# A change to a kernel

A Trainium2 kernel in raw Bass. Each change is traced through the code before it is run; then its result is given, and at the end why.

## The inputs

From the reference program:

~~~python
D_MODEL = 2048
BATCH = 1
SEQ = 512
DEPTH = 1
CHUNK = 64
Q_BLOCK = 128
EPS = 1e-6
ATT_HEADS = 8
ATT_KV_HEADS = 2
HEAD_DIM = 128
ATT_WIDTH = ATT_HEADS * HEAD_DIM
KV_WIDTH = ATT_KV_HEADS * HEAD_DIM
IDX_HEADS = 16
IDX_DIM = 64
INDEX_TOPK = 256
ROPE_THETA = 500000.0
ROPE_FRACTION = 4
SSM_GROUP_CH = 16
SSM_GROUPS = 32
SSM_WIDTH = SSM_GROUPS * SSM_GROUP_CH
SSM_STATE = 64
DT_MIN = 0.001
DT_MAX = 0.1
N_BRANCH = 2
SPLITS = (ATT_WIDTH, KV_WIDTH, KV_WIDTH, ATT_WIDTH,
          IDX_HEADS * IDX_DIM, IDX_DIM, IDX_HEADS,
          SSM_WIDTH, SSM_WIDTH,
          N_BRANCH * D_MODEL)
IN_WIDTH = sum(SPLITS)
kernel_name = "hybrid_dsa_s5_gated_merge"
_drawn_inputs = setup_inputs
def setup_inputs(seed: int = 0) -> dict:
    key = jax.random.key(seed)
    ks = jax.random.split(key, 20)
    f32 = jnp.float32
    def nrm(k, shape, scale):
        return jax.random.normal(k, shape, f32) * scale
    x = jax.random.normal(ks[0], (BATCH, SEQ, D_MODEL), f32)
    offset = jax.random.randint(ks[1], (BATCH, 1), 0, 4096, dtype=jnp.int32)
    positions = offset + jnp.arange(SEQ, dtype=jnp.int32)[None, :]
    g_norm = 1.0 + nrm(ks[2], (DEPTH, D_MODEL), 0.01)
    w_in = nrm(ks[3], (DEPTH, D_MODEL, IN_WIDTH), D_MODEL ** -0.5)
    b_merge = nrm(ks[4], (DEPTH, N_BRANCH * D_MODEL), 0.01)
    a_re = -0.5 + nrm(ks[5], (DEPTH, SSM_GROUPS, SSM_STATE), 0.01)
    a_im = (math.pi * jnp.arange(SSM_STATE, dtype=f32))[None, None, :] + nrm(ks[6], (DEPTH, SSM_GROUPS, SSM_STATE), 0.01)
    log_dt = jax.random.uniform(ks[7], (DEPTH, SSM_GROUPS), f32, math.log(DT_MIN), math.log(DT_MAX))
    ssm_b_re = nrm(ks[8], (DEPTH, SSM_GROUPS, SSM_STATE, SSM_GROUP_CH), (2 * SSM_GROUP_CH) ** -0.5)
    ssm_b_im = nrm(ks[9], (DEPTH, SSM_GROUPS, SSM_STATE, SSM_GROUP_CH), (2 * SSM_GROUP_CH) ** -0.5)
    ssm_c_re = nrm(ks[10], (DEPTH, SSM_GROUPS, SSM_GROUP_CH, SSM_STATE), SSM_STATE ** -0.5)
    ssm_c_im = nrm(ks[11], (DEPTH, SSM_GROUPS, SSM_GROUP_CH, SSM_STATE), SSM_STATE ** -0.5)
    ssm_d = nrm(ks[12], (DEPTH, SSM_GROUPS, SSM_GROUP_CH), 1.0)
    w_glu = nrm(ks[13], (DEPTH, SSM_WIDTH, SSM_WIDTH), SSM_WIDTH ** -0.5)
    b_glu = nrm(ks[14], (DEPTH, SSM_WIDTH), 0.01)
    w_att_out = nrm(ks[15], (DEPTH, ATT_WIDTH, D_MODEL), ATT_WIDTH ** -0.5)
    w_ssm_out = nrm(ks[16], (DEPTH, SSM_WIDTH, D_MODEL), SSM_WIDTH ** -0.5)
    w_out = nrm(ks[17], (DEPTH, D_MODEL, D_MODEL), D_MODEL ** -0.5)
    g_final = 1.0 + nrm(ks[18], (D_MODEL,), 0.01)
    return {"x": x, "positions": positions, "g_norm": g_norm, "w_in": w_in, "b_merge": b_merge,
            "a_re": a_re, "a_im": a_im, "log_dt": log_dt, "ssm_b_re": ssm_b_re, "ssm_b_im": ssm_b_im,
            "ssm_c_re": ssm_c_re, "ssm_c_im": ssm_c_im, "ssm_d": ssm_d, "w_glu": w_glu, "b_glu": b_glu,
            "w_att_out": w_att_out, "w_ssm_out": w_ssm_out, "w_out": w_out, "g_final": g_final}
def setup_inputs(seed=0):
    import zlib
    import numpy as np
    out = dict(_drawn_inputs(seed))
    spreads = {}
    factors = {'g_norm': 8.0,
     'b_merge': 42.529,
     'a_re': 64.0,
     'a_im': 48.168,
     'log_dt': 49.48,
     'ssm_b_re': 64.0,
     'ssm_b_im': 64.0,
     'ssm_c_re': 64.0,
     'ssm_c_im': 64.0,
     'b_glu': 64.0,
     'g_final': 32.297}
    for name, (base, spread) in spreads.items():
        noise = np.random.default_rng([zlib.crc32(name.encode()), seed]).standard_normal(out[name].shape)
        drawn = base * np.exp(spread * noise) if base else spread * noise
        out[name] = __import__('jax').numpy.asarray(drawn.astype(out[name].dtype))
    for name, factor in factors.items():
        out[name] = (out[name] * factor).astype(out[name].dtype)
    return out
~~~

## The kernel

This version passes the check below. Parts that the changes do not touch are left out, as marked.

~~~python
from contextlib import ExitStack
import concourse.bass as bass
import numpy as np
from concourse import mybir
F32 = mybir.dt.float32
F32R = mybir.dt.float32r
I32 = mybir.dt.int32
ALU = mybir.AluOpType
ACT = mybir.ActivationFunctionType
AX_X = mybir.AxisListType.X
P = 128
SEQ = 512
D = 2048
TOK = SEQ // P
KD = D // P
EPS = 1e-6
HEADS, KV_HEADS, HD = 8, 2, 128
ATT_W, KV_W = HEADS * HD, KV_HEADS * HD
IDX_HEADS, IDX_DIM, TOPK, CHUNK = 16, 64, 128, 64
THETA = 500000.0
GROUPS, GCH, STATE = 32, 16, 64
SSM_W = GROUPS * GCH
PAIRS = GROUPS // 2
QUADS = PAIRS // 4
WIDTHS = (ATT_W, KV_W, KV_W, ATT_W, IDX_HEADS * IDX_DIM, IDX_DIM, IDX_HEADS, SSM_W, SSM_W, 2 * D)
COL_Q, COL_K, COL_V, COL_AG, COL_QI, COL_KI, COL_WI, COL_U, COL_SG, COL_MERGE = (
# ... lines 27 to 34 left out
PI = float(np.pi)
INV_2PI = float(1.0 / (2.0 * np.pi))
E_BASE = 32
# ... lines 38 to 42 left out
UNIT0, TILE0 = {}, {}
_u = _t = 0
for _name, _n, _k in SEGMENTS:
    UNIT0[_name], TILE0[_name] = _u, _t
    _u, _t = _u + _n, _t + _n * _k
# ... lines 48 to 53 stand in the diff
        m, e = np.frexp(x)
        part = float(np.ldexp(np.round(m * 4096.0), e - 12))
        parts.append(part)
        x = x - part
    return parts
def constants():
    row = np.arange(P)
    freq = np.zeros((P, 6), np.float32)
    half = HD // 8
# ... lines 63 to 65 left out
    half = IDX_DIM // 8
# ... lines 67 to 74 left out
def hybrid_kernel(nc, x, positions, g_norm, w_in, b_merge, a_re, a_im, log_dt, b_re, b_im, c_re, c_im, d_skip,
                  w_glu, b_glu, w_att_out, w_ssm_out, w_out, g_final, c_cols, c_ident, c_parity, out):
    w_in_v = w_in[0].rearrange("(k p) n -> p k n", p=P)
    w_att_v = w_att_out[0].rearrange("(k p) n -> p k n", p=P)
    w_ssm_v = w_ssm_out[0].rearrange("(k p) n -> p k n", p=P)
    w_glu_v = w_glu[0].rearrange("(k p) n -> p k n", p=P)
# ... lines 81 to 86 stand in the diff
        def region(size):
            at = cursor[0]
            cursor[0] += size
            return at
        def at(name, offset, shape, dt=F32):
            return nc.alloc_sbuf_tensor_at(name, [P] + shape, dt, offset=offset)
        KB = 1024
# ... lines 94 to 97 left out
        w_lo = at("w_lo", w_at, [SLOTS, UNIT], F32R)
        w_hi = at("w_hi", region(8 * KB * SLOTS), [SLOTS, UNIT], F32R)
        uT = at("uT", region(8 * KB), [QUADS, SEQ])
# ... lines 101 to 109 stand in the diff
            size = int(np.prod(shape)) * 4
# ... lines 111 to 116 stand in the diff
        kT = take("kT", [KV_HEADS, SEQ])
# ... lines 118 to 125 stand in the diff
        vT = take("vT", [KV_HEADS, SEQ])
        pos_i = at("pos_i", o[0] - 4 * KB, [SEQ], I32)
        pos_f = at("pos_f", o[0] - 2 * KB, [SEQ])
        assert o[0] <= r1 + 32 * KB
# ... lines 130 to 138 left out
        o[0] = r2 + 16 * KB
        b_raw = take("b_raw", [2, PAIRS, GCH])
        b_bar = at("b_bar", o[0], [2, PAIRS, GCH])
        b_lo = [None, at("b_lo1", o[0] - 2 * KB, [QUADS, P], F32R)]
# ... lines 143 to 149 stand in the diff
        o[0] = r2
        prod = take("prod", [2, SEQ])
        x_ri = take("x_ri", [2, 2, SEQ])
        u_hi, u_lo = take("u_hi", [SEQ], F32R), take("u_lo", [SEQ], F32R)
# ... lines 154 to 169 left out
        assert o[0] <= r3 + 16 * KB
        a_lo = at("a_lo", r3, [HEADS, SEQ], F32R)
        s_hi = at("s_hi", r3, [QUADS, SEQ], F32R)
        s_lo = at("s_lo", r3 + 8 * KB, [QUADS, SEQ], F32R)
# ... lines 174 to 182 stand in the diff
        assert cursor[0] <= nc.sbuf_usable_end, cursor[0]
        nc.alloc_sbuf_tensor("arena", [P, (cursor[0] - nc.sbuf_base) // 4], F32)
        banks = [ctx.enter_context(nc.psum_tensor(f"bank{i}", [P, 512], F32)) for i in range(8)]
        stream_bank, pair_bank, turn_bank, sum_bank = banks[0:2], banks[2:4], banks[4:6], banks[6:8]
        def sem(name):
            return ctx.enter_context(nc.semaphore(name))
        raw_loaded = [sem(f"raw_loaded{i}") for i in range(SLOTS)]
        high_done, split_done = sem("high_done"), sem("split_done")
        tile_done, tile_free = sem("tile_done"), sem("tile_free")
        x_loaded = [sem(f"x_loaded{t}") for t in range(TOK)]
        ident_loaded, consts_loaded, g_loaded, ssm_loaded = (sem(n) for n in ("ident_loaded", "consts_loaded", "g_loaded", "ssm_loaded"))
        rstd_ready = sem("rstd_ready")
        rms_done, h_turned, h_high, h_low = (sem(n) for n in ("rms_done", "h_turned", "h_high", "h_low"))
        h_ready = sem("h_ready")
        v_step, a_step = sem("v_step"), sem("a_step")
        ang_ready, table_done = sem("ang_ready"), sem("table_done")
        kidx_ready = sem("kidx_ready")
        qidx_ready, logit_done, relu_done, acc_done = (sem(n) for n in ("qidx_ready", "logit_done", "relu_done", "acc_done"))
        wv_turned, wv_ready = sem("wv_turned"), sem("wv_ready")
        qk_ready = sem("qk_ready")
        scores_done, masked, exp_done, probs_ready, p_turned, pT_ready, pv_done, att_ready = (
            sem(n) for n in ("scores_done", "masked", "exp_done", "probs_ready", "p_turned", "pT_ready", "pv_done", "att_ready"))
        a_high, a_low = sem("a_high"), sem("a_low")
        par_go, par_done = sem("par_go"), sem("par_done")
        ssm_w_ready, ssm_w_turned, c_w_done = sem("ssm_w_ready"), sem("ssm_w_turned"), sem("c_w_done")
        bu_done, bu_used, x_ready, y_done, y_ready, gelu_done = (
            sem(n) for n in ("bu_done", "bu_used", "x_ready", "y_done", "y_ready", "gelu_done"))
        gate_ready, gate_used = sem("gate_ready"), sem("gate_used")
        s_ready, g_ready, m_high, m_low = sem("s_ready"), sem("g_ready"), sem("m_high"), sem("m_low")
        bank_taken, squares_done, final_done, stored = (sem(n) for n in ("bank_taken", "squares_done", "final_done", "stored"))
        scale_ready, rest_ready, final_rest_done = sem("scale_ready"), sem("rest_ready"), sem("final_rest_done")
        xg_ready = sem("xg_ready")
# ... lines 215 to 220 stand in the diff
                if u >= UNIT0[name]:
                    return TILE0[name] + (u - UNIT0[name] + 1) * k
            return 0
# ... lines 224 to 228 left out
        def units(name):
            n = dict((s, c) for s, c, _ in SEGMENTS)[name]
            return range(UNIT0[name], UNIT0[name] + n)
        LAST_UNIT = UNIT0["out"] + 16
        @block.sync
        def _(sp):
            def raw(slot, k):
                return w_raw[:, slot, :].rearrange("p (k n) -> p k n", k=k)
            def load(u, k, source):
                if u >= SLOTS:
                    sp.wait_ge(tile_done, tiles_through(u - SLOTS))
                sp.dma_start(raw(u % SLOTS, k), source).then_inc(raw_loaded[u % SLOTS], 16)
            def w_in_cols(col):
                return w_in_v[:, :, col:col + P]
            sp.dma_start(xt[:, 0, :], x_v[0]).then_inc(x_loaded[0], 16)
            sp.dma_start(ident[:, :], c_ident).then_inc(ident_loaded, 16)
            sp.dma_start(g_row[:, :], g_norm.to_broadcast([P, D])).then_inc(g_loaded, 16)
            for t in range(1, TOK):
                sp.dma_start(xt[:, t, :], x_v[t]).then_inc(x_loaded[t], 16)
# ... lines 248 to 250 left out
            for dst, src in ((cols[:, :], c_cols), (pos_i[:, :], positions.to_broadcast([P, SEQ]))):
                sp.dma_start(dst, src).then_inc(consts_loaded, 16)
            for i, u in enumerate(units("qidx")):
                load(u, KD, w_in_cols(COL_QI + P * i))
            with nc.allow_non_contiguous_dma(reason="one column per feature tile"):
                sp.dma_start(g_cols[:, 0:32], b_merge[0].rearrange("(c p) -> p c", p=P)).then_inc(ssm_loaded, 16)
                sp.dma_start(g_cols[:, 32:36], b_glu[0].rearrange("(c p) -> p c", p=P)).then_inc(ssm_loaded, 16)
                sp.dma_start(g_cols[:, 36:40], d_skip[0].rearrange("(q g) c -> (g c) q", q=QUADS)).then_inc(ssm_loaded, 16)
            for name, col in (("k", COL_K), ("v", COL_V), ("q", COL_Q), ("attgate", COL_AG), ("u", COL_U)):
                for i, u in enumerate(units(name)):
# ... lines 261 to 269 stand in the diff
            for i, u in enumerate(units("ssmout")):
                load(u, 4, w_ssm_v[:, :, SSM_W * i:SSM_W * (i + 1)])
            for i, u in enumerate(units("merge1")):
                load(u, KD, w_in_cols(COL_MERGE + D + EARLY * P + P * i))
            for half in range(2):
                for c in range(8):
                    load(UNIT0["out"] + 8 * half + c, 2, w_out_v[:, 2 * c:2 * c + 2, half * 1024:half * 1024 + 1024])
                if half == 0:
                    sp.wait_ge(gate_used, 2 * KD)
                    for t in range(TOK):
                        sp.dma_start(res[:, t, :], x_v[t]).then_inc(res_loaded, 16)
                    sp.wait_ge(m_low, KD)
                    sp.dma_start(g_last[:, :], g_final.rearrange("(a d) -> a d", a=1).to_broadcast([P, D])
                                 ).then_inc(gf_loaded, 16)
            for t in range(TOK):
                sp.wait_ge(final_done, t + 1)
                sp.dma_start(out_v[t][:, 0:V_COLS], res[:, t, 0:V_COLS]).then_inc(stored, 16)
                sp.wait_ge(final_rest_done, t + 1)
                sp.dma_start(out_v[t][:, V_COLS:D], res[:, t, V_COLS:D]).then_inc(stored, 16)
# ... lines 289 to 302 left out
        def _(pe):
# ... lines 304 to 353 left out
            product_high_first(stream_bank[0][0:width, :],
                               [(w_hi[:, 0, k * width:(k + 1) * width], w_lo[:, 0, k * width:(k + 1) * width], k)
                                for k in range(KD)], h_hi, h_lo).then_inc(tile_done, 1)
# ... lines 357 to 365 left out
            last.then_inc(wv_turned, 1)
            for i in range(1, 8):
                qi(1 + i, i)
            idx_items = [(b, h) for b in range(1, TOK) for h in range(IDX_HEADS)]
# ... lines 370 to 384 stand in the diff
                unit = project(name, h_hi, h_lo, KD)
                for i in range(count):
                    first = ITEMS_PER_UNIT * done
# ... lines 388 to 390 left out
                    if (name, i) == ("q", 0):
                        pe.wait_ge(wv_ready, 1)
                        pe.wait_ge(tile_free, TILE0["v"] + KV_HEADS)
# ... lines 394 to 397 left out
                        last.then_inc(wv_turned, 1)
# ... lines 399 to 438 left out
            attout = project("attout", [a_hi[:, k, :] for k in range(8)], [a_lo[:, k, :] for k in range(8)], 8)
# ... lines 440 to 463 left out
            def bu_of(j):
# ... lines 465 to 472 left out
                rows = [slice(32 * ((j + p) % 4), 32 * ((j + p) % 4) + 32) for p in (0, 1)]
# ... lines 474 to 498 left out
            for half in range(2):
                for c in range(8):
# ... lines 501 to 523 left out
                    last.then_inc(tile_done, 1)
        @block.scalar
        def _(act):
            count = [0]
            def link(ins):
                count[0] += 1
                ins.then_inc(a_step, 1)
                act.wait_ge(a_step, count[0])
            highs = [0]
            def high_through(u_last):
                for u in range(highs[0], min(u_last + 1, LAST_UNIT)):
                    n_el = KD * (IDX_DIM + IDX_HEADS) if u == 0 else UNIT
                    act.wait_ge(raw_loaded[u % SLOTS], 16 * (u // SLOTS + 1))
                    nc.scalar.activation(w_hi[:, u % SLOTS, 0:n_el], w_raw[:, u % SLOTS, 0:n_el], ACT.Copy).then_inc(high_done, 1)
                highs[0] = max(highs[0], u_last + 1)
            def copy_tile(t, dst, src, func=ACT.Copy, **kw):
# ... lines 540 to 550 stand in the diff
                if t + 1 < TOK:
                    rms_of(t + 1)
                for kq in range(4):
                    n = 4 * t + kq
                    act.wait_ge(h_turned, n + 1)
                    nc.scalar.activation(act_hi[:, 4 * kq:4 * kq + 4, t * P:(t + 1) * P],
                                         banks[n % 8][:, :].rearrange("p (k n) -> p k n", k=4), ACT.Copy).then_inc(h_high, 1)
                if t >= 1:
                    high_through(t - 1)
            act.wait_ge(tile_done, 1)
            nc.scalar.activation(k_raw[0:IDX_DIM, :], stream_bank[0][0:IDX_DIM, :], ACT.Copy).then_inc(kidx_raw, 1)
            nc.scalar.activation(w_idxT[IDX_DIM:IDX_DIM + IDX_HEADS, :], stream_bank[0][IDX_DIM:IDX_DIM + IDX_HEADS, :],
                                 ACT.Copy).then_inc(tile_free, 1)
            for w in range(2):
# ... lines 565 to 571 stand in the diff
            act.wait_ge(wv_turned, 1)
            nc.scalar.activation(w_idx[:, :, :].rearrange("p t h -> p (t h)"), turn_bank[0][:, 0:TOK * IDX_HEADS], ACT.Copy,
                                 scale=IDX_HEADS ** -0.5).then_inc(wv_ready, 1)
# ... lines 575 to 579 left out
            with nc.allow_non_contiguous_dma(reason="one column per pair of groups"):
                for g in range(2):
                    rows = slice(STATE * g, STATE * g + STATE)
                    act.dma_start(par[rows, 0, :], a_re[0].rearrange("(j g) p -> g p j", g=2)[g]).then_inc(par_loaded, 16)
                    act.dma_start(par[rows, 1, :], a_im[0].rearrange("(j g) p -> g p j", g=2)[g]).then_inc(par_loaded, 16)
# ... lines 585 to 587 left out
            for dst in [kT[:, i, :] for i in range(2)] + [vT[:, i, :] for i in range(2)] + [qT[:, i, :] for i in range(8)]:
                for item in range(ITEMS_PER_UNIT):
# ... lines 590 to 595 left out
                    nc.scalar.activation(relu[:, n % 2, 0:(b + 1) * P], pair_bank[n % 2][:, 0:(b + 1) * P], ACT.Relu,
                                         scale=IDX_DIM ** -0.5).then_inc(relu_done, 1)
# ... lines 598 to 600 left out
                if t == TILE0["q"]:
                    act.wait_ge(wv_turned, 2)
# ... lines 603 to 607 left out
            def attention_step(s):
                if s < len(items):
# ... lines 610 to 612 left out
                    nc.scalar.activation(probs[:, s % 3, 0:(b + 1) * P], probs[:, s % 3, 0:(b + 1) * P], ACT.Exp,
                                         bias=small[:, 64 + s:65 + s], scale=HD ** -0.5, accum_out=small[:, 96 + s:97 + s]
                                         ).then_inc(exp_done, 1)
                if 2 <= s < len(items) + 2:
                    i = s - 2
                    b, h = items[i]
                    act.wait_ge(p_turned, i + 1)
                    if i >= 2:
# ... lines 621 to 630 stand in the diff
                copy_tile(t, gate_a[:, i, :], stream_bank[t % 2][:, :], ACT.Silu)
                high_through(UNIT0["attgate"] + i + 2)
                if i == 2:
                    act.wait_ge(par_loaded, 6 * 16)
                    nc.scalar.activation(par[:, 3, :], par[:, 2, :], ACT.Exp).then_inc(par_done, 1)
                    act.wait_ge(par_go, 2)
# ... lines 637 to 648 stand in the diff
                    for h in range(HEADS):
# ... lines 650 to 655 stand in the diff
            for r, src in enumerate((b_re, b_im)):
                for g in range(2):
                    act.dma_start(b_raw[STATE * g:STATE * g + STATE, r, :, :],
                                  src[0].rearrange("(j g) p c -> g p j c", g=2)[g]).then_inc(bc_loaded, 16)
            for r, src in enumerate((c_re, c_im)):
                for g in range(2):
                    act.dma_start(c_nat[:, r, :, STATE * g:STATE * g + STATE],
                                  src[0].rearrange("(q g) c p -> (g c) q p", q=QUADS)).then_inc(bc_loaded, 16)
# ... lines 664 to 672 stand in the diff
                    nc.scalar.activation(c_w[:, 1, :, :].rearrange("p q n -> p (q n)"), turn_bank[1][:, :], ACT.Copy, scale=-1.0
                                         ).then_inc(c_w_done, 1)
            def gelu(q):
                act.wait_ge(y_ready, q + 1)
# ... lines 677 to 691 stand in the diff
                if j >= 2:
                    act.wait_ge(gate_used, j - 1)
                if j == 0:
                    act.wait_ge(ssm_loaded, 3 * 16)
                act.wait_ge(tile_done, t + 1)
                nc.scalar.activation(gate[:, j % 2, :], stream_bank[t % 2][:, :], ACT.Sigmoid, bias=g_cols[:, j:j + 1]
                                     ).then_inc(tile_free, 1)
# ... lines 699 to 706 stand in the diff
            act.wait_ge(x_ready, PAIRS)
            for i in range(QUADS):
                t = TILE0["ssmgate"] + i
# ... lines 710 to 716 left out
            def merge1_gate(j):
                act.wait_ge(gate_used, KD + j - 1)
                t = merge1_tile(j)
                copy_tile(t, gate[:, j % 2, :], stream_bank[t % 2][:, :], ACT.Sigmoid, bias=g_cols[:, 16 + j:17 + j])
            def high_of_merge(k):
                act.wait_ge(gate_used, KD + k + 1)
                nc.scalar.activation((s_hi if k < QUADS else act_hi)[:, k, :], ya[:, k, :], ACT.Copy).then_inc(m_high, 1)
# ... lines 724 to 737 left out
            act.wait_ge(tile_done, TILE0["out"])
# ... lines 739 to 747 left out
            for half in range(2):
                high_through(LAST_UNIT - 1 if half == 1 else UNIT0["out"] + 9)
                for t in range(TOK):
                    for c in range(2):
                        act.wait_ge(bank_taken, n + 1)
                        col = 160 + 4 * t + 2 * half + c
                        lo = half * 1024 + c * 512
                        link(nc.scalar.activation(ya[:, 0, :], res[:, t, lo:lo + 512], ACT.Square, accum_out=small[:, col:col + 1]))
# ... lines 756 to 762 stand in the diff
            scale_rest(TOK - 1)
        @block.vector
        def _(dve):
            v = nc.vector
            count = [0]
            def link(ins):
                count[0] += 1
                ins.then_inc(v_step, 1)
                dve.wait_ge(v_step, count[0])
            lows = [0]
            def low_through(u_last):
                for u in range(lows[0], min(u_last + 1, LAST_UNIT)):
                    n_el = KD * (IDX_DIM + IDX_HEADS) if u == 0 else UNIT
                    dve.wait_ge(high_done, u + 1)
                    v.tensor_tensor(w_lo[:, u % SLOTS, 0:n_el], w_raw[:, u % SLOTS, 0:n_el],
                                    w_hi[:, u % SLOTS, 0:n_el].bitcast(F32), ALU.subtract).then_inc(split_done, 1)
                lows[0] = max(lows[0], u_last + 1)
# ... lines 780 to 788 left out
            def rotate(buf, table, partner, n_rows=P, col0=0):
                n_cols = buf.shape[-1]
                t = tmp[0:n_rows, 0:n_cols]
                link(v.stream_shuffle(t, buf, partner))
# ... lines 793 to 800 stand in the diff
                    dve.wait_ge(h_high, n + 1)
                    part = (slice(None), slice(4 * kq, 4 * kq + 4), slice(t * P, (t + 1) * P))
                    v.tensor_tensor(act_lo[part], banks[n % 8][:, :].rearrange("p (k n) -> p k n", k=4),
                                    act_hi[part].bitcast(F32), ALU.subtract).then_inc(h_low, 1)
            def norm(t):
                dve.wait_ge(rms_done, t + 1)
                v.reciprocal(small[:, 4 + t:5 + t], small[:, 8 + t:9 + t]).then_inc(rstd_ready, 1)
# ... lines 808 to 811 left out
                else:
                    dve.wait_ge(xg_ready, t)
                    v.tensor_scalar(xt[:, t, :], xg[:, t - 1, :], small[:, 4 + t:5 + t], None, ALU.mult).then_inc(h_ready, 1)
# ... lines 815 to 827 left out
            for w in range(2):
                if w == 1:
                    dve.wait_ge(table_done, 2)
                link(v.tensor_scalar(ang[:, 0, :], pos_f[:, :], cols[:, 2 - 2 * w:3 - 2 * w], None, ALU.mult))
                reduce_angle(ang[:, 0, :], tmp[:, :])
                v.scalar_tensor_tensor(ang[:, 1, :], ang[:, 0, :], -1.0, ang[:, 0, :], ALU.mult, ALU.max).then_inc(ang_ready, 1)
# ... lines 834 to 837 left out
            head_partner = [(q + 16) % 32 for q in range(32)]
            dve.wait_ge(kidx_raw, 1)
            dve.wait_ge(table_done, 2)
# ... lines 841 to 849 stand in the diff
                link(rotate(raw, rot_idx, idx_partner, P, P))
                low_through(UNIT0["qidx"] + i + 2)
                for h in (2 * i, 2 * i + 1):
# ... lines 853 to 863 left out
            def add_item(n):
# ... lines 865 to 869 left out
                else:
                    ins = v.scalar_tensor_tensor(scores[b], r, w, scores[b], ALU.mult, ALU.add)
# ... lines 872 to 911 left out
            def tt(o_, a_, b_, op):
                link(v.tensor_tensor(o_, a_, b_, op))
# ... lines 914 to 935 left out
            rotors = [(p_(COS), p_(SIN))] + [(rot[:, 0, l, :], rot[:, 1, l, :]) for l in range(8)]
            for (c_, s_), (c2, s2) in zip(rotors, rotors[1:]):
                tt(p_(T1), c_, c_, ALU.mult)
                tt(p_(T2), s_, s_, ALU.mult)
# ... lines 940 to 945 stand in the diff
                if s < len(items):
                    b, h = items[s]
                    dve.wait_ge(scores_done, s + 1)
                    if s >= 3:
                        dve.wait_ge(p_turned, s - 2)
                    v.tensor_tensor_reduce(probs[:, s % 3, 0:(b + 1) * P], pair_bank[s % 2][:, 0:(b + 1) * P], biases[b], 1.0,
                                           REPLACED, ALU.add, ALU.max, small[:, 32 + s:33 + s]).then_inc(masked, 1)
# ... lines 953 to 958 stand in the diff
                    dve.wait_ge(exp_done, i + 1)
                    link(v.reciprocal(small[:, 128 + i:129 + i], small[:, 96 + i:97 + i]))
                    pr = probs[:, i % 3, 0:(b + 1) * P]
                    v.tensor_scalar(pr, pr, small[:, 128 + i:129 + i], None, ALU.mult).then_inc(probs_ready, 1)
                if s >= 3:
# ... lines 964 to 966 left out
                    if b == 0:
                        dve.wait_ge(tile_free, TILE0["attgate"] + h + 1)
                    ga = gate_a[:, h, b * P:(b + 1) * P]
                    v.tensor_tensor(ga, sum_bank[i % 2][:, 0:P], ga, ALU.mult).then_inc(att_ready, 1)
                if s in low_after:
                    low_through(low_after[s])
            for h in range(HEADS):
# ... lines 974 to 981 stand in the diff
                tt(b_bar[:, r, :, :], b_raw[:, r, :, :], spread(p_(CR), GCH), ALU.mult)
                tt(t_b, b_raw[:, 1 - r, :, :], spread(p_(CI), GCH), ALU.mult)
                tt(b_bar[:, r, :, :], b_bar[:, r, :, :], t_b, op)
            for r in range(2):
# ... lines 986 to 1012 stand in the diff
                v.scalar_tensor_tensor(uT[:, q, :], uT[:, q, :], g_cols[:, 36 + q:37 + q], sum_bank[q % 2][:, :],
                                       ALU.mult, ALU.add).then_inc(y_ready, 1)
            def mark(ins):
# ... lines 1016 to 1030 stand in the diff
            low_through(UNIT0["merge0"] + 1)
            dve.wait_ge(tile_done, TILE0["merge0"])
            for r in range(2):
# ... lines 1034 to 1086 stand in the diff
            low_through(UNIT0["ssmgate"] + 2)
            y_of_quad(QUADS - 1)
            def split_s(k, ready):
                link(v.tensor_copy(s_hi[:, k, :], uT[:, k, :]))
                v.tensor_tensor(s_lo[:, k, :], uT[:, k, :], s_hi[:, k, :].bitcast(F32), ALU.subtract).then_inc(ready, 1)
# ... lines 1092 to 1095 left out
            for n_, seg, gate_ in ((0, "ssmgate", gate_s), (1, "glu", gate_glu)):
                for k in range(QUADS):
                    dve.wait_ge(tile_free, TILE0[seg] + k + 1)
# ... lines 1099 to 1157 left out
~~~

## The check

Each version is built for the chip and then run in the instruction-level simulator with its race detector on. The run must end, and the outputs must be finite and agree with the reference within bounds. A version can fail by a data race, a semaphore race, a deadlock, NaN or inf, wrong values, a read of memory that it has not written, or a refusal by the build. The simulator fills memory that was never written with NaN and refuses most reads of bytes that still belong to an earlier tile.

## Change 1, to the kernel above

~~~diff
--- before.py
+++ after.py
@@ -48,6 +48,8 @@
 ITEMS_PER_UNIT = 4
 ATT_STEPS = {("attgate", 6): range(0, 5), ("attgate", 7): range(5, 10),
              ("u", 0): range(10, 18), ("u", 1): range(18, 27), ("u", 2): range(27, 35)}
+E_LEVELS = range(5, 9)
+E_POINTS = {("u", 3): range(35, 40), ("attout", 0): range(40, 48), ("attout", 1): range(48, 56), ("attout", 2): range(56, 65)}
 def split12(x):
     parts = []
     for _ in range(3):
@@ -81,6 +83,7 @@
     w_out_v = w_out[0].rearrange("(k p) n -> p k n", p=P)
     x_v = x[0].rearrange("(t p) d -> t p d", p=P)
     out_v = out[0].rearrange("(t p) d -> t p d", p=P)
+    e_dram = nc.dram_tensor("e_tables", (PAIRS, P, 2, SEQ), F32).ap()
     with ExitStack() as ctx:
         base = -(-nc.sbuf_base // 32) * 32
         cursor = [base]
@@ -101,9 +104,12 @@
         ident = at("ident", region(KB // 2), [P])
         cols = at("cols", region(32), [6])
         g_cols = at("g_cols", region(160), [40])
-        small = at("small", region(KB), [256])
+        small = at("small", region(960), [240])
         par = at("par", region(18 * 64), [18, PAIRS])
-        rot = at("rot", region(KB), [2, 8, PAIRS])
+        rot_at = region(KB)
+        rot = at("rot", rot_at, [2, 8, PAIRS])
+        w_idx = at("w_idx", rot_at, [TOK, IDX_HEADS])
+        cursor[0] = -(-cursor[0] // 128) * 128
         r1 = region(32 * KB)
         o = [r1]
         def take(name, shape, dt=F32):
@@ -111,6 +117,9 @@
             here = o[0]
             o[0] += size
             return at(name, here, shape, dt)
+        e_base = at("e_base", r1 + 18 * KB, [2, PAIRS, E_BASE])
+        e_prod = at("e_prod", r1 + 22 * KB, [2, SEQ // 2])
+        e_temp = at("e_temp", r1 + 22 * KB, [2, PAIRS, E_BASE // 2])
         rot_idx = take("rot_idx", [2, SEQ])
         rot_head = take("rot_head", [2, SEQ])
         kidx_hi = take("kidx_hi", [SEQ], F32R)
@@ -118,8 +127,7 @@
         w_idxT = at("w_idxT", o[0], [SEQ])
         v_tok = take("v_tok", [TOK, KV_W])
         tmp = take("tmp", [SEQ])
-        kidx_lo = take("kidx_lo", [SEQ], F32R)
-        w_idx = take("w_idx", [TOK, IDX_HEADS])
+        kidx_lo = take("kidx_lo", [2, SEQ], F32R)
         relu = at("relu", o[0], [2, SEQ])
         k_raw = at("k_raw", o[0], [SEQ])
         pT = take("pT", [2, SEQ])
@@ -143,7 +151,6 @@
         b_hi = take("b_hi", [2, QUADS, P], F32R)
         c_w = at("c_w", o[0], [2, QUADS, P])
         b_blk = take("b_blk", [2, QUADS, 4, 2, GCH])
-        e_base = at("e_base", o[0], [2, PAIRS, E_BASE])
         c_nat = take("c_nat", [2, QUADS, P])
         parity = take("parity", [P])
         assert o[0] <= r2 + 32 * KB
@@ -174,9 +181,9 @@
         o[0] = r3
         e_tab = take("e_tab", [2, 2, SEQ])
         prod2 = take("prod2", [2, SEQ])
-        e_prod = take("e_prod", [2, SEQ // 2])
         b_lo[0] = take("b_lo0", [QUADS, P], F32R)
         r4 = region(4 * KB)
+        e_made = [at("e_made0", r1 + 28 * KB, [2, SEQ]), at("e_made1", r4, [2, SEQ])]
         gate = at("gate", r4, [2, SEQ])
         ang = at("ang", r4, [2, SEQ])
         q_raw = at("q_raw", r4, [2, SEQ])
@@ -215,6 +222,7 @@
         res_loaded, gf_loaded, bank_done = sem("res_loaded"), sem("gf_loaded"), sem("bank_done")
         kidx_raw, nmax_ready, bc_loaded, par_loaded = (sem(n) for n in ("kidx_raw", "nmax_ready", "bc_loaded", "par_loaded"))
         b_split, u_high, u_low, e_grown, e_scaled = (sem(n) for n in ("b_split", "u_high", "u_low", "e_grown", "e_scaled"))
+        e_stored, e_loaded = ([sem(f"{n}{i}") for i in range(2)] for n in ("e_stored", "e_loaded"))
         block = ctx.enter_context(nc.Block())
         def tiles_through(u):
             for name, n, k in reversed(SEGMENTS):
@@ -261,9 +269,21 @@
                     load(u, KD, w_in_cols(col + P * i))
             for i, u in enumerate(units("attout")):
                 load(u, 8, w_att_v[:, :, 2 * P * i:2 * P * (i + 1)])
-            for name, col in (("merge0", COL_MERGE), ("ssmgate", COL_SG)):
-                for i, u in enumerate(units(name)):
-                    load(u, KD, w_in_cols(col + P * i))
+            def load_e(j):
+                if j >= 2:
+                    sp.wait_ge(x_ready, j - 1)
+                else:
+                    sp.wait_ge(tile_done, TILE0["merge0"])
+                sp.dma_start(e_tab[:, j % 2, :, :], e_dram[j]).then_inc(e_loaded[j % 2], 16)
+            for stored_ in e_stored:
+                sp.wait_ge(stored_, 16 * PAIRS // 2)
+            for n, u in enumerate([*units("merge0"), *units("ssmgate")]):
+                load(u, KD, w_in_cols(COL_MERGE + P * n if n < KD else COL_SG + P * (n - KD)))
+                if n == 2:
+                    load_e(0)
+                    load_e(1)
+                if 4 <= n < PAIRS + 2:
+                    load_e(n - 2)
             load(UNIT0["glu"], 4, w_glu_v)
             for i, u in enumerate(units("merge1_first")):
                 load(u, KD, w_in_cols(COL_MERGE + D + P * i))
@@ -370,15 +390,14 @@
             def indexer_item(n):
                 b, h = idx_items[n]
                 if n == 0:
-                    pe.wait_ge(kidx_ready, 2)
+                    pe.wait_ge(kidx_ready, 4)
                 if b == 1 and h % 2 == 0:
                     pe.wait_ge(qidx_ready, h // 2 + 1)
                 if n >= 2:
                     pe.wait_ge(relu_done, n - 1)
-                rows = slice(IDX_DIM * (h % 2), IDX_DIM * (h % 2) + IDX_DIM)
                 q, keys = q_parts(h)[:, (b - 1) * P:b * P], slice(0, (b + 1) * P)
                 nc.tensor.matmul(pair_bank[n % 2][:, keys], q, kidx_hi[:, keys], start=True, stop=False)
-                nc.tensor.matmul(pair_bank[n % 2][:, keys], q[rows], kidx_lo[rows, keys], start=False, stop=True
+                nc.tensor.matmul(pair_bank[n % 2][:, keys], q, kidx_lo[:, h % 2, keys], start=False, stop=True
                                  ).then_inc(logit_done, 1)
             done = 0
             for name, count in (("k", 2), ("v", 2), ("q", 8)):
@@ -540,11 +559,11 @@
                 act.wait_ge(tile_done, t + 1)
                 nc.scalar.activation(dst, src, func, **kw).then_inc(tile_free, 1)
             act.wait_ge(par_go, 1)
-            link(nc.scalar.activation(small[:, 252:253], small[:, 250:251], ACT.Sqrt))
+            link(nc.scalar.activation(small[:, 238:239], small[:, 236:237], ACT.Sqrt))
             def rms_of(t):
                 act.wait_ge(x_loaded[t], 16)
                 link(nc.scalar.activation(square[:, :], xt[:, t, :], ACT.Square, accum_out=small[:, t:t + 1]))
-                nc.scalar.activation(small[:, 8 + t:9 + t], small[:, t:t + 1], ACT.Sqrt, bias=small[:, 250:251], scale=1.0 / D
+                nc.scalar.activation(small[:, 8 + t:9 + t], small[:, t:t + 1], ACT.Sqrt, bias=small[:, 236:237], scale=1.0 / D
                                      ).then_inc(rms_done, 1)
             rms_of(0)
             for t in range(TOK):
@@ -565,7 +584,7 @@
                 table = (rot_idx, rot_head)[w]
                 act.wait_ge(ang_ready, w + 1)
                 nc.scalar.activation(table[:, 1, :], ang[:, 0, :], ACT.Sin, scale=cols[:, 3 - 2 * w:4 - 2 * w]).then_inc(table_done, 1)
-                nc.scalar.activation(table[:, 0, :], ang[:, 1, :], ACT.Sin, scale=-1.0, bias=small[:, 251:252]).then_inc(table_done, 1)
+                nc.scalar.activation(table[:, 0, :], ang[:, 1, :], ACT.Sin, scale=-1.0, bias=small[:, 237:238]).then_inc(table_done, 1)
             act.wait_ge(table_done, 4)
             copy_tile(1, q_raw[:, 0, 0:SEQ - P], stream_bank[1][:, 0:SEQ - P])
             high_through(3)
@@ -621,10 +640,21 @@
                         act.wait_ge(pv_done, i - 1)
                     nc.scalar.activation(pT[:, i % 2, 0:(b + 1) * P], turn_bank[i % 2][:, 0:(b + 1) * P], ACT.Copy
                                          ).then_inc(pT_ready, 1)
+            def e_point(n):
+                if n % len(E_LEVELS) == 0 and n:
+                    j = n // len(E_LEVELS) - 1
+                    act.wait_ge(e_grown, 5 * (j + 1))
+                    act.dma_start(e_dram[j], e_made[j % 2][:, :, :]).then_inc(e_stored[j % 2], 16)
+                if n < len(E_LEVELS) * PAIRS:
+                    j, l = n // len(E_LEVELS), E_LEVELS[n % len(E_LEVELS)]
+                    act.wait_ge(e_grown, n + j + 1)
+                    nc.scalar.activation(e_prod[:, :, 0:2 ** l], e_made[j % 2][:, :, 0:2 ** l], ACT.Copy, scale=rot[:, 1, l - 1, j:j + 1]
+                                         ).then_inc(e_scaled, 1)
             for i in range(HEADS):
                 steps = ATT_STEPS.get(("attgate", i), ())
                 for s in steps:
                     attention_step(s)
+                    e_point(s)
                     if s == steps[3 * len(steps) // 4]:
                         high_through(UNIT0["attgate"] + i + 2)
                 t = TILE0["attgate"] + i
@@ -637,12 +667,13 @@
                     nc.scalar.activation(par[:, 5, :], par[:, 4, :], ACT.Exp).then_inc(par_done, 1)
                     act.wait_ge(par_go, 3)
                     nc.scalar.activation(par[:, 9, :], par[:, 8, :], ACT.Sin).then_inc(par_done, 1)
-                    nc.scalar.activation(par[:, 11, :], par[:, 10, :], ACT.Sin, scale=-1.0, bias=small[:, 251:252]
+                    nc.scalar.activation(par[:, 11, :], par[:, 10, :], ACT.Sin, scale=-1.0, bias=small[:, 237:238]
                                          ).then_inc(par_done, 1)
             for i in range(QUADS):
                 steps = ATT_STEPS.get(("u", i), ())
                 for s in steps:
                     attention_step(s)
+                    e_point(s)
                     if s == steps[3 * len(steps) // 4]:
                         high_through(UNIT0["u"] + i + 2)
                 if i == QUADS - 1:
@@ -650,6 +681,8 @@
                         act.wait_ge(att_ready, 24 + h + 1)
                         nc.scalar.activation(a_hi[:, h, :], gate_a[:, h, :], ACT.Copy).then_inc(a_high, 1)
                     high_through(UNIT0["u"] + i + 2)
+                    for n in E_POINTS["u", i]:
+                        e_point(n)
                 t = TILE0["u"] + i
                 copy_tile(t, uT[:, i, :], stream_bank[t % 2][:, :])
             act.wait_ge(a_low, HEADS)
@@ -664,9 +697,14 @@
             act.dma_start(parity[:, :], c_parity).then_inc(bc_loaded, 16)
             for i in range(16):
                 t = TILE0["attout"] + i
+                if i == 14:
+                    for stored_ in e_stored:
+                        act.wait_ge(stored_, 16 * PAIRS // 2)
                 copy_tile(t, ya[:, i, :], stream_bank[t % 2][:, :])
                 if i % 2 == 0:
                     high_through(UNIT0["attout"] + i // 2 + 2)
+                    for n in E_POINTS.get(("attout", i // 2), ()):
+                        e_point(n)
                 if i == 11:
                     act.wait_ge(ssm_w_turned, 1)
                     nc.scalar.activation(c_w[:, 0, :, :].rearrange("p q n -> p (q n)"), turn_bank[0][:, :], ACT.Copy)
@@ -677,15 +715,8 @@
                 nc.scalar.activation(uT[:, q, :], uT[:, q, :], ACT.Gelu_apprx_tanh).then_inc(gelu_done, 1)
             def u_high_part(q):
                 nc.scalar.activation(u_hi[:, :], uT[:, q, :], ACT.Copy).then_inc(u_high, 1)
-            def e_scale(j):
-                for i in range(4):
-                    n = E_BASE << i
-                    act.wait_ge(e_grown, 5 * j + i + 1)
-                    nc.scalar.activation(e_prod[:, :, 0:n], e_tab[:, j % 2, :, 0:n], ACT.Copy, scale=rot[:, 1, 4 + i, j:j + 1]
-                                         ).then_inc(e_scaled, 1)
             act.wait_ge(tile_done, TILE0["merge0"])
             u_high_part(0)
-            e_scale(0)
             for j in range(KD):
                 t = TILE0["merge0"] + j
                 high_through(UNIT0["merge0"] + j + 2)
@@ -699,8 +730,6 @@
                 if j % 4 == 3 and j + 1 < PAIRS:
                     act.wait_ge(bu_done, j + 1)
                     u_high_part((j + 1) // 4)
-                if j + 1 < PAIRS:
-                    e_scale(j + 1)
                 if j >= 6 and (j - 6) % 4 == 0:
                     gelu((j - 6) // 4)
             high_through(UNIT0["ssmgate"] + 2)
@@ -756,7 +785,7 @@
                         n += 1
                     if half == 1:
                         link(nc.scalar.activation(ya[:, 1, 0:4], small[:, 160 + 4 * t:164 + 4 * t], ACT.Copy, accum_out=small[:, 180 + t:181 + t]))
-                        nc.scalar.activation(small[:, 184 + t:185 + t], small[:, 180 + t:181 + t], ACT.Sqrt, bias=small[:, 250:251],
+                        nc.scalar.activation(small[:, 184 + t:185 + t], small[:, 180 + t:181 + t], ACT.Sqrt, bias=small[:, 236:237],
                                              scale=1.0 / D).then_inc(squares_done, 1)
                         if t:
                             scale_rest(t - 1)
@@ -793,8 +822,8 @@
                 link(v.tensor_tensor(t, t, table[0:n_rows, 1, col0:col0 + n_cols], ALU.mult))
                 link(v.tensor_tensor(buf, buf, table[0:n_rows, 0, col0:col0 + n_cols], ALU.mult))
                 return v.tensor_tensor(buf, buf, t, ALU.add)
-            link(v.memset(small[:, 250:251], EPS))
-            v.memset(small[:, 251:252], PI / 2).then_inc(par_go, 1)
+            link(v.memset(small[:, 236:237], EPS))
+            v.memset(small[:, 237:238], PI / 2).then_inc(par_go, 1)
             def low_of_h(t):
                 for kq in range(4):
                     n = 4 * t + kq
@@ -841,9 +870,10 @@
             link(rotate(k_raw[0:IDX_DIM, :], rot_idx, idx_partner, IDX_DIM))
             for rows in (slice(0, IDX_DIM), slice(IDX_DIM, P)):
                 link(v.tensor_copy(kidx_hi[rows, :], k_raw[0:IDX_DIM, :]))
-            for rows in (slice(0, IDX_DIM), slice(IDX_DIM, P)):
-                v.tensor_tensor(kidx_lo[rows, :], k_raw[0:IDX_DIM, :], kidx_hi[0:IDX_DIM, :].bitcast(F32), ALU.subtract
+            for half, rows in enumerate((slice(0, IDX_DIM), slice(IDX_DIM, P))):
+                v.tensor_tensor(kidx_lo[rows, half, :], k_raw[0:IDX_DIM, :], kidx_hi[0:IDX_DIM, :].bitcast(F32), ALU.subtract
                                 ).then_inc(kidx_ready, 1)
+                v.memset(kidx_lo[rows, 1 - half, :].bitcast(F32), 0.0).then_inc(kidx_ready, 1)
             for i in range(8):
                 dve.wait_ge(tile_free, TILE0["qidx"] + i + 1)
                 raw = q_raw[:, i % 2, 0:SEQ - P]
@@ -940,6 +970,36 @@
                 tt(c2, p_(T1), p_(T2), ALU.subtract)
                 link(v.scalar_tensor_tensor(s2, c_, 2.0, s_, ALU.mult, ALU.mult))
             low_through(UNIT0["attgate"] + 6)
+            def spread(col, n_):
+                return col.unsqueeze(2).to_broadcast([P, PAIRS, n_])
+            link(v.memset(e_base[:, 0, :, 0:1], 1.0))
+            link(v.memset(e_base[:, 1, :, 0:1], 0.0))
+            for l in range(5):
+                n_ = 2 ** l
+                er, ei = e_base[:, 0, :, 0:n_], e_base[:, 1, :, 0:n_]
+                rr, ri = spread(rotors[l][0], n_), spread(rotors[l][1], n_)
+                ta, tb = e_temp[:, 0, :, 0:n_], e_temp[:, 1, :, 0:n_]
+                tt(ta, er, rr, ALU.mult)
+                tt(tb, ei, ri, ALU.mult)
+                tt(e_base[:, 0, :, n_:2 * n_], ta, tb, ALU.subtract)
+                tt(ta, er, ri, ALU.mult)
+                tt(tb, ei, rr, ALU.mult)
+                tt(e_base[:, 1, :, n_:2 * n_], ta, tb, ALU.add)
+            dve.wait_ge(wv_turned, 2)
+            def e_point(n):
+                if n:
+                    j, l = (n - 1) // len(E_LEVELS), E_LEVELS[(n - 1) % len(E_LEVELS)]
+                    n_, rr = 2 ** l, rotors[l][0][:, j:j + 1]
+                    er, ei = e_made[j % 2][:, 0, :], e_made[j % 2][:, 1, :]
+                    dve.wait_ge(e_scaled, n)
+                    v.scalar_tensor_tensor(er[:, n_:2 * n_], er[:, 0:n_], rr, e_prod[:, 1, 0:n_], ALU.mult, ALU.subtract)
+                    v.scalar_tensor_tensor(ei[:, n_:2 * n_], ei[:, 0:n_], rr, e_prod[:, 0, 0:n_], ALU.mult, ALU.add
+                                           ).then_inc(e_grown, 1)
+                if n % len(E_LEVELS) == 0 and n < len(E_LEVELS) * PAIRS:
+                    j = n // len(E_LEVELS)
+                    if j >= 2:
+                        dve.wait_ge(e_stored[j % 2], 16 * (j // 2))
+                    v.tensor_copy(e_made[j % 2][:, :, 0:E_BASE], e_base[:, :, j, :]).then_inc(e_grown, 1)
             low_after = {1: 28, 4: 29, 9: 30, 17: 31, 25: 32, 34: 33}
             items = [(b, h) for b in range(TOK) for h in range(HEADS)]
             for s in range(len(items) + 3):
@@ -953,6 +1013,7 @@
                     dve.wait_ge(masked, s + 1)
                     v.tensor_scalar(small[:, 64 + s:65 + s], small[:, 32 + s:33 + s], -(HD ** -0.5), None, ALU.mult
                                     ).then_inc(nmax_ready, 1)
+                e_point(s)
                 if 1 <= s <= len(items):
                     i = s - 1
                     b, h = items[i]
@@ -974,8 +1035,11 @@
                 dve.wait_ge(a_high, h + 1)
                 v.tensor_tensor(a_lo[:, h, :], gate_a[:, h, :], a_hi[:, h, :].bitcast(F32), ALU.subtract).then_inc(a_low, 1)
             low_through(UNIT0["u"] + 5)
-            def spread(col, n_):
-                return col.unsqueeze(2).to_broadcast([P, PAIRS, n_])
+            for n in E_POINTS["u", 3]:
+                e_point(n)
+            low_through(UNIT0["attout"] + 2)
+            for n in E_POINTS["attout", 0]:
+                e_point(n)
             dve.wait_ge(bc_loaded, 9 * 16)
             t_b = b_blk[:, 0, :, :, 0:1, :].rearrange("p q a b c -> p (q a b) c")
             for r, op in ((0, ALU.subtract), (1, ALU.add)):
@@ -986,27 +1050,17 @@
                 for g in range(2):
                     dst = b_blk[:, r, :, :, g:g + 1, :].rearrange("p q a b c -> p (q a b) c")
                     link(v.tensor_scalar(dst, b_bar[:, r, :, :], cols[:, 4 + g:5 + g], None, ALU.mult))
-            low_through(UNIT0["attout"] + 2)
             par_b = parity[:, :].unsqueeze(1).to_broadcast([P, QUADS, P])
             link(v.tensor_tensor(c_nat[:, 0, :, :], c_nat[:, 0, :, :], par_b, ALU.mult))
             v.tensor_tensor(c_nat[:, 1, :, :], c_nat[:, 1, :, :], par_b, ALU.mult).then_inc(ssm_w_ready, 1)
+            for i in (1, 2):
+                low_through(UNIT0["attout"] + i + 2)
+                for n in E_POINTS["attout", i]:
+                    e_point(n)
             low_through(UNIT0["attout"] + 7)
             dve.wait_ge(ssm_w_turned, 1)
             for r in range(2):
                 link(v.tensor_copy(b_hi[:, r, :, :].rearrange("p q n -> p (q n)"), pair_bank[r][:, :]))
-            link(v.memset(e_base[:, 0, :, 0:1], 1.0))
-            link(v.memset(e_base[:, 1, :, 0:1], 0.0))
-            for l in range(5):
-                n_ = 2 ** l
-                er, ei = e_base[:, 0, :, 0:n_], e_base[:, 1, :, 0:n_]
-                rr, ri = spread(rotors[l][0], n_), spread(rotors[l][1], n_)
-                ta, tb = b_raw[:, 0, :, 0:n_], b_raw[:, 1, :, 0:n_]
-                tt(ta, er, rr, ALU.mult)
-                tt(tb, ei, ri, ALU.mult)
-                tt(e_base[:, 0, :, n_:2 * n_], ta, tb, ALU.subtract)
-                tt(ta, er, ri, ALU.mult)
-                tt(tb, ei, rr, ALU.mult)
-                tt(e_base[:, 1, :, n_:2 * n_], ta, tb, ALU.add)
             def y_of_quad(q):
                 dve.wait_ge(ssm_loaded, 3 * 16)
                 dve.wait_ge(y_done, 4 * q + 4)
@@ -1016,15 +1070,6 @@
                 count[0] += 1
                 ins.then_inc(v_step, 1)
                 return count[0]
-            def e_start(j):
-                v.tensor_copy(e_tab[:, j % 2, :, 0:E_BASE], e_base[:, :, j, :]).then_inc(e_grown, 1)
-            def e_double(j, l):
-                n_, rr = 2 ** l, rotors[l][0][:, j:j + 1]
-                er, ei = e_tab[:, j % 2, 0, :], e_tab[:, j % 2, 1, :]
-                dve.wait_ge(e_scaled, 4 * j + l - 4)
-                v.scalar_tensor_tensor(er[:, n_:2 * n_], er[:, 0:n_], rr, e_prod[:, 1, 0:n_], ALU.mult, ALU.subtract)
-                v.scalar_tensor_tensor(ei[:, n_:2 * n_], ei[:, 0:n_], rr, e_prod[:, 0, 0:n_], ALU.mult, ALU.add
-                                       ).then_inc(e_grown, 1)
             def u_low_part(q):
                 dve.wait_ge(u_high, q + 1)
                 v.tensor_tensor(u_lo[:, :], uT[:, q, :], u_hi[:, :].bitcast(F32), ALU.subtract).then_inc(u_low, 1)
@@ -1034,53 +1079,41 @@
                 v.tensor_tensor(b_lo[r][:, :, :].rearrange("p q n -> p (q n)"), pair_bank[r][:, :],
                                 b_hi[:, r, :, :].rearrange("p q n -> p (q n)").bitcast(F32), ALU.subtract).then_inc(b_split, 1)
             u_low_part(0)
-            e_start(0)
-            for l in range(5, 9):
-                e_double(0, l)
             p0, p1, p2, p3 = prod[:, 0, :], prod[:, 1, :], prod2[:, 0, :], prod2[:, 1, :]
             zr, zi = p0, p2
             for j in range(PAIRS):
                 er, ei = e_tab[:, j % 2, 0, :], e_tab[:, j % 2, 1, :]
                 br, bi = (pair_bank, turn_bank)[j % 2][0][:, :], (pair_bank, turn_bank)[j % 2][1][:, :]
-                nxt = j + 1 < PAIRS
-                dve.wait_ge(e_grown, 5 * (j + 1))
+                dve.wait_ge(e_loaded[j % 2], 16 * (j // 2 + 1))
                 dve.wait_ge(bu_done, j + 1)
                 v.tensor_tensor(p0, br, er, ALU.mult)
                 v.tensor_tensor(p1, bi, ei, ALU.mult)
                 v.tensor_tensor(p2, bi, er, ALU.mult)
                 v.tensor_tensor(p3, br, ei, ALU.mult).then_inc(bu_used, 1)
                 low_through(UNIT0["merge0"] + j + 2)
-                if nxt:
-                    e_start(j + 1)
-                if nxt and j % 4 == 3:
+                if j + 1 < PAIRS and j % 4 == 3:
                     u_low_part((j + 1) // 4)
                 dve.wait_ge(bu_used, j + 1)
                 v.tensor_tensor(zr, p0, p1, ALU.add)
                 a = mark(v.tensor_tensor(zi, p2, p3, ALU.subtract))
                 dve.wait_ge(tile_free, TILE0["merge0"] + j + 1)
                 v.tensor_tensor(ya[:, j, :], ya[:, j, :], gate[:, j % 2, :], ALU.mult).then_inc(gate_used, 1)
-                if nxt:
-                    e_double(j + 1, 5)
                 dve.wait_ge(v_step, a)
                 mag = p_(MAG)[:, j:j + 1].to_broadcast([P, SEQ])
-                v.tensor_tensor_scan(zr, mag, zr, 0.0, ALU.mult, ALU.add)
-                a = mark(v.tensor_tensor_scan(zi, mag, zi, 0.0, ALU.mult, ALU.add))
-                if nxt:
-                    e_double(j + 1, 6)
+                a = mark(v.tensor_tensor_scan(zr, mag, zr, 0.0, ALU.mult, ALU.add))
+                b = mark(v.tensor_tensor_scan(zi, mag, zi, 0.0, ALU.mult, ALU.add))
                 dve.wait_ge(v_step, a)
                 v.tensor_tensor(p1, zr, er, ALU.mult)
-                v.tensor_tensor(p3, zi, ei, ALU.mult)
+                dve.wait_ge(v_step, b)
+                a = mark(v.tensor_tensor(p3, zi, ei, ALU.mult))
                 v.tensor_tensor(p0, zr, ei, ALU.mult)
-                a = mark(v.tensor_tensor(p2, zi, er, ALU.mult))
-                if nxt:
-                    e_double(j + 1, 7)
-                dve.wait_ge(v_step, a)
+                b = mark(v.tensor_tensor(p2, zi, er, ALU.mult))
                 if j >= 2:
                     dve.wait_ge(y_done, j - 1)
+                dve.wait_ge(v_step, a)
                 v.tensor_tensor(x_ri[:, j % 2, 0, :], p1, p3, ALU.subtract)
+                dve.wait_ge(v_step, b)
                 v.tensor_tensor(x_ri[:, j % 2, 1, :], p0, p2, ALU.add).then_inc(x_ready, 1)
-                if nxt:
-                    e_double(j + 1, 8)
                 if j >= 5 and j % 4 == 1:
                     y_of_quad(j // 4 - 1)
                 dve.wait_ge(x_ready, j + 1)
~~~

### Trace

**1. Hunks in order.**
- Adds `E_LEVELS` 5..8, `E_POINTS` and the DRAM scratch `e_dram` (16, 128, 2, 512).
- `small` goes from 256 to 240 columns. `w_idx` moves onto `rot`'s bytes. The cursor is rounded to 128.
- `e_base`, `e_prod` and `e_temp` go into r1. `kidx_lo` doubles. `e_made` is at r1+28K and at r4. `b_lo0` moves down.
- New semaphores `e_stored`, `e_loaded`.
- SP merges two load loops and adds `load_e`.
- PE indexer: full-height second matmul, `kidx_ready` 4.
- - ACT: constants at columns 236 and 237, the first `Sqrt`'s output at 238; `e_point` replaces `e_scale`.
- DVE: `kidx_lo` zero halves, early `e_base`, `e_point`, and a pair loop without doublings.

**2. Bytes of r1.** In KiB: `rot_idx` 0-4, `rot_head` 4-8, `kidx_hi` 8-10, `kT` 10-14, `v_tok` (with `w_idxT`) 14-18, `tmp` 18-20, `kidx_lo` 20-24, `relu`/`pT` 24-28, `vT` 28-32. The assert `o[0] <= r1 + 32 * KB` holds with equality. `e_base` is 2·16·32·4 = 4096 bytes, 18-22, over `tmp` and the first half of `kidx_lo`. `e_prod` and `e_temp` are 2 KiB each, 22-24. `e_made0` is 28-32, over `vT`.

**3. Does PE still read `kidx_lo` or `vT` when DVE overwrites them?** The `e_base` build follows the rotors. Indexer products feed `relu`, whose sums are DVE's `add_item` calls; their call sites are left out, but the scores must be finished before the masks that attention uses. `vT` is read by the transposes that end in `wv_turned`; `dve.wait_ge(wv_turned, 2)` stands before the first `e_point`, so `e_made0` is safe. `tmp` is DVE's own scratch, and DVE has waited for its earlier uses of it.

**4. `w_idx` over `rot`.** ACT writes it before `wv_ready`; `add_item` reads it on DVE. `rot` is first written in the rotor loop, later on DVE. `e_point` on ACT reads `rot[:, 1, l - 1, j:j + 1]` only after `e_grown`, behind linked rotor writes. `rotors[l]` is `rot` level l-1, so l = 5 gives 4, as before.

**5. Indexer values.** For h even, `kidx_lo[:, 0]` holds the low part in rows 0-63; rows 64-127 are zeroed by the half = 1 trip (1 - half = 0). For h odd, `[:, 1]` is the mirror. The full-height product therefore equals the old half-height one. Four increments, and `pe.wait_ge(kidx_ready, 4)`. The zeros go through an F32 view into bytes PE reads as F32R; zero is exact in both. The Trainium skill does not say whether a build objects.

**6. `e_point` counts.** After DVE's point n, `e_grown` is n doublings plus n//4+1 starts.
- n = 0: start, 1; ACT waits 0+0+1.
- n = 1: 2; ACT waits 2.
- n = 4: doubling 4 makes 5; ACT's store waits 5·1, then its scaling waits 4+1+1 = 6, which the start of j = 1 gives.
- n = 35: j = 8, 44 on both sides.
- n = 64: the store of j = 15 waits 80 = 64+16.

DVE at n needs `e_scaled` n, which ACT's point n-1 supplies. `e_prod` is rewritten at n only after doubling n was counted. The start of j = 2 (n = 8) waits `e_stored[0] >= 16`; store 0 was issued at ACT's n = 4. Each parity has one store in flight, so partial DMA increments cannot mix.

**7. Can the attention pipeline cycle?** DVE step s issues the mask and `nmax_ready`, then `e_point(s)`, then waits for `exp_done` of s-1. ACT step s needs `nmax_ready` s first, then `p_turned` of s-2, whose probs DVE made in step s-1; only then `e_point(s)`. ACT leans on DVE's same step, DVE on ACT's earlier one. `low_after` follows `e_point` on DVE: s = 4 needs unit 29, rounded by ACT at s = 3; s = 34 needs 33, done at s = 33. No cycle shows; PE's step lines are left out.

**8. The remaining points.** Points 35..39: ACT runs `high_through(UNIT0["u"] + 5)` before them, DVE the matching `low_through`. Points 40..47: ACT at attout i = 0 after `high_through(attout + 2)`; DVE's `low_through(attout + 2)` now precedes them, and `ssm_w_ready` already followed that call. Points 48..55 pair with `attout + 3` at i = 2, and 56..64 with `attout + 4` at i = 4. Tile 4 needs unit attout+2, already split. Matched.

**9. ACT writes `ya` during attout.** `ya`'s placement is left out. The added wait at i == 14, together with 28 KiB = 14·2 KiB, suggests r1. Then rows 9-11 lie on `e_base` and `e_prod`, written after ACT's point 64 at i = 4, which waited for all 80 growths. Rows 14-15 lie on `e_made0`, written after both `e_stored` reach 16·8 = 128. `gate`, on `e_made1`, is written later still.

**10. SP order.** SP waits 128 on both `e_stored` before merge0. The stores need weights only through attout+4, loaded earlier. ACT's first demand for merge0 is at i = 12, after its last store was issued. At n = 2 SP loads merge0+2, then `load_e(0)` waits for attout's last tile; ACT at i = 14 needs only merge0+1. At n = 4, `load_e(2)` waits `x_ready` 1, pair 0, which needs merge0+2. At n = 17, `load_e(15)` waits 14; DVE's j = 15 asks for merge0+17, already loaded. Columns: n = 16 gives `COL_SG`.

**11. `e_tab` hazards.** `a_lo` shares r3; `tile_done` at merge0 proves its reads finished. For j = 2 the load waits `x_ready` 1, past all pair 0 reads. DVE waits `16 * (j // 2 + 1)`: 16 for j = 0, 1, 32 for j = 2, 128 for j = 15. Parity loads never overlap, since j+2 waits on a pair that consumed j. The DRAM read follows full store completion, as the Trainium skill's DMA page demands. `b_lo0`, at r3+12K, is written after merge0's `tile_done`.

**12. The pair loop without doublings.** The removed `e_double` calls sat between dependent DVE operations. Now `a` marks the scan of zr and `b` the scan of zi; p1 waits for a, p3 for b. p0 = zr·ei runs in place after p1 has read zr. The subtraction waits for p3's mark, which lies behind p1 in the strict queue; the addition waits for p2's mark, behind p0. Two `v_step` increments may be outstanding, but both come from DVE in FIFO order, so no other increment can meet the first wait.

**13. Space and columns.** `small` falls by 64 bytes and rounding adds at most 96; 192+960 is already a multiple of 128, so with a 128-aligned base nothing is added. Printed columns reach 238. Left-out uses above 239 cannot be seen.

**14. Weighing.** No fault was reached. The riskiest new access is `e_made0` on `vT` and, apparently, on `ya`'s last rows; `dve.wait_ge(wv_turned, 2)` and the i == 14 wait on `e_stored` close it. Leftover doubt lies in unseen aliases and the F32 zeroing. The forecast is a pass.

Verdict before the run: it passes the check (chance of passing: 77 in 100).

### Result

The version passed the check. It also gave the right result on a Trainium2 chip.

## Why change 1 passed

A near version failed with a semaphore race:

~~~text
SemaphoreRace: Activation (I-6502) increments semaphore 180:e_stored from 16 to 32 and is not ordered after DVE (I-8328)'s wait for it >= 16, which can be met by Activation (I-6466) (incremented it to 16) and also by this update: on hardware the wait may pass after either.
~~~

From that version to this one:

~~~diff
--- before.py
+++ after.py
@@ -223,5 +223,5 @@
         kidx_raw, nmax_ready, bc_loaded, par_loaded = (sem(n) for n in ("kidx_raw", "nmax_ready", "bc_loaded", "par_loaded"))
         b_split, u_high, u_low, e_grown, e_scaled = (sem(n) for n in ("b_split", "u_high", "u_low", "e_grown", "e_scaled"))
-        e_stored, e_loaded = sem("e_stored"), [sem(f"e_loaded{i}") for i in range(2)]
+        e_stored, e_loaded = ([sem(f"{n}{i}") for i in range(2)] for n in ("e_stored", "e_loaded"))
         block = ctx.enter_context(nc.Block())
         def tiles_through(u):
@@ -276,5 +276,6 @@
                     sp.wait_ge(tile_done, TILE0["merge0"])
                 sp.dma_start(e_tab[:, j % 2, :, :], e_dram[j]).then_inc(e_loaded[j % 2], 16)
-            sp.wait_ge(e_stored, 16 * PAIRS)
+            for stored_ in e_stored:
+                sp.wait_ge(stored_, 16 * PAIRS // 2)
             for n, u in enumerate([*units("merge0"), *units("ssmgate")]):
                 load(u, KD, w_in_cols(COL_MERGE + P * n if n < KD else COL_SG + P * (n - KD)))
@@ -644,5 +645,5 @@
                     j = n // len(E_LEVELS) - 1
                     act.wait_ge(e_grown, 5 * (j + 1))
-                    act.dma_start(e_dram[j], e_made[j % 2][:, :, :]).then_inc(e_stored, 16)
+                    act.dma_start(e_dram[j], e_made[j % 2][:, :, :]).then_inc(e_stored[j % 2], 16)
                 if n < len(E_LEVELS) * PAIRS:
                     j, l = n // len(E_LEVELS), E_LEVELS[n % len(E_LEVELS)]
@@ -698,5 +699,6 @@
                 t = TILE0["attout"] + i
                 if i == 14:
-                    act.wait_ge(e_stored, 16 * PAIRS)
+                    for stored_ in e_stored:
+                        act.wait_ge(stored_, 16 * PAIRS // 2)
                 copy_tile(t, ya[:, i, :], stream_bank[t % 2][:, :])
                 if i % 2 == 0:
@@ -997,5 +999,5 @@
                     j = n // len(E_LEVELS)
                     if j >= 2:
-                        dve.wait_ge(e_stored, 16 * (j - 1))
+                        dve.wait_ge(e_stored[j % 2], 16 * (j // 2))
                     v.tensor_copy(e_made[j % 2][:, :, 0:E_BASE], e_base[:, :, j, :]).then_inc(e_grown, 1)
             low_after = {1: 28, 4: 29, 9: 30, 17: 31, 25: 32, 34: 33}
~~~

The fragile place is the reuse of an `e_made` buffer. At n = 8 DVE first runs doubling 8, which brings `e_grown` to 8+2 = 10. ACT's `act.wait_ge(e_grown, 5 * (j + 1))` for j = 1 can then pass and issue store 1. Only afterwards does DVE wait for store 0 before copying `e_base` over `e_made[0]`, so stores 0 and 1 can be in flight together.

In the near version both raised one `e_stored`, and DVE waited `16 * (j - 1)`, that is 16 for j = 2. The message shows this shape: I-6502 raises 16 to 32, unordered after I-8328's wait, which I-6466 should meet. Only j = 2 makes DVE wait for 16, and ACT issues its stores in order, so I-6466 is store 0 and I-6502 is store 1.

The message says that either update can meet the wait, and the Trainium skill's DMA page says how: a semaphore shared by two DMAs in flight can fill from the later one's early engine completions, before the first has landed.

Here `.then_inc(e_stored[j % 2], 16)` and `dve.wait_ge(e_stored[j % 2], 16 * (j // 2))` separate them. Store 2 needs `e_grown` 15, which DVE reaches only after its wait for store 0, so each semaphore has one store in flight. `e_loaded` follows the same pattern, with `sp.wait_ge(x_ready, j - 1)`.

The trace in hindsight. The forecast was right. Step 6 decided it: "Each parity has one store in flight, so partial DMA increments cannot mix" is what the near version lacks. Step 6 has one false formula: "After DVE's point n, `e_grown` is n doublings plus n//4+1 starts" gives 81 at n = 64; no start is made there, so it is 80, as the same step's last bullet has it.

Steps 3, 7 and 9 rested on left-out lines: the `wv_turned` transposes, PE's attention steps and the place of `ya`. The passes settle these, and the doubt about the zeroing through an F32 view, for this build and input.

To carry over. When results are streamed out by DMA from two alternating buffers, check whether the next store can be issued both before the wait for the previous one has passed and before the previous one has completed; if so, a wait for the previous store's count alone is not sound on a semaphore that both raise, and giving each buffer its own semaphore, as here, cures it.
